# A change to a kernel

A Trainium2 kernel in raw Bass. Each change is traced through the code before it is run; then its result is given, and at the end why.

## The inputs

From the reference program:

~~~python
D_MODEL = 1024
BATCH = 1
SEQ = 256
DEPTH = 1
HEAD_DIM = 64
N_HEADS_DIL = 8
N_HEADS_MOBA = 8
N_HEADS_SELF = N_HEADS_DIL + N_HEADS_MOBA
DIL_WIDTH = N_HEADS_DIL * HEAD_DIM
MOBA_WIDTH = N_HEADS_MOBA * HEAD_DIM
MIX_WIDTH = DIL_WIDTH + MOBA_WIDTH
DILATION_PAIRS = ((128, 1), (512, 4), (2048, 16))
MOBA_BLOCK = 256
MOBA_TOPK = 3
MOBA_QCHUNK = 16
N_BUCKETS = 32
MAX_DISTANCE = 2048
N_MEM = 256
N_HEADS_MEM = 4
HEAD_DIM_MEM = D_MODEL // N_HEADS_MEM
D_FF = 2816
CONV_WIDTH = 3
EPS = 1e-6
NEG_INF = -1e30
DEPTH_2 = 2
GRID_W = 64
CTX_LEN = 256
N_Q_HEADS = 8
N_KV_HEADS = 2
GQA_GROUP = N_Q_HEADS // N_KV_HEADS
HEAD_DIM_2 = 128
ATTN_WIDTH = N_Q_HEADS * HEAD_DIM_2
KV_WIDTH = N_KV_HEADS * HEAD_DIM_2
ROPE_THETA = 10000.0
ROPE_FREQS = HEAD_DIM_2 // 4
Q_BLOCK = 128
ATTN_SCALE = 1.0 / math.sqrt(HEAD_DIM_2)
GMLP_WIDTH = D_MODEL
GMLP_GROUPS = 4
GMLP_GROUP_DIM = GMLP_WIDTH // GMLP_GROUPS
CHUNK = 128
CONV_WIDTH_2 = D_MODEL
CONV_KERNEL = 31
N_BRANCHES = 3
def setup_inputs(seed=0):
    out = dict(first_inputs(seed))
    for name, value in second_inputs(seed + 1).items():
        if name != "x":
            out[name + "_2"] = value
    return out
def setup_inputs(seed=0):
    import zlib
    import numpy as np
    out = dict(_drawn_inputs(seed))
    spreads = {}
    factors = {'g_out_dil': 4.975,
     'g_out_moba': 4.935,
     'g_cross': 8.0,
     'g_mem': 8.0,
     'g_ffn': 4.575,
     'conv_b': 6.783,
     'ctx_2': 2.95,
     'q_norm_g_2': 8.0,
     'k_norm_g_2': 8.0,
     'conv_b_2': 7.782,
     'conv_norm_b_2': 8.0}
    for name, (base, spread) in spreads.items():
        noise = np.random.default_rng([zlib.crc32(name.encode()), seed]).standard_normal(out[name].shape)
        drawn = base * np.exp(spread * noise) if base else spread * noise
        out[name] = __import__('jax').numpy.asarray(drawn.astype(out[name].dtype))
    for name, factor in factors.items():
        out[name] = (out[name] * factor).astype(out[name].dtype)
    return out
~~~

## The kernel

This version passes the check below. Parts that the changes do not touch are left out, as marked.

~~~python
import math
from contextlib import ExitStack
import numpy as np
import concourse.bass as bass
from concourse import mybir
F32 = mybir.dt.float32
F32R = mybir.dt.float32r
I32 = mybir.dt.int32
ALU = mybir.AluOpType
ACT = mybir.ActivationFunctionType
AX = mybir.AxisListType
P = 128
S = 256
D = 1024
KT = D // P
NQ = 4
NW = 512
# ... lines 18 to 25 left out
GRID_W, ROPE_THETA = 64, 10000.0
HD2, QH, KVH = 128, 8, 2
Q_OFF, K_OFF = 0, 1024
GU_OFF, GV_OFF, CG_OFF, GATE_OFF = 1536, 2560, 3584, 5632
TAPS2, PAD2 = 31, 15
GELU_A, GELU_B = 0.7978845608028654, 0.044715
LAYERS = 2
class Step:
    def __init__(self, kind, after=None, **args):
        self.kind, self.after = kind, after or {}
        self.of = args.get("of")
        self.l, self.s, self.h, self.g = args.get("l"), args.get("s"), args.get("h"), args.get("g")
        self.c, self.j, self.half = args.get("c"), args.get("j"), args.get("half")
        self.res, self.xn, self.src, self.dst = args.get("res"), args.get("xn"), args.get("src"), args.get("dst")
        self.slot, self.own, self.out = args.get("slot"), args.get("own"), args.get("out")
        self.scale, self.shift, self.imm, self.banks = (args.get(k) for k in ("scale", "shift", "imm", "banks"))
        self.ready, self.wait, self.tab, self.tk = (args.get(k) for k in ("ready", "wait", "tab", "tk"))
        self.rq, self.rk, self.gv, self.gu = (args.get(k) for k in ("rq", "rk", "gv", "gu"))
# ... lines 44 to 49 stand in the diff
def toeplitz_constants():
    d = np.arange(384) - (P - 1)
    n = np.maximum(d, 0)
    exact = N_BUCKETS // 2
# ... lines 54 to 63 left out
def rope_constants():
    freqs = HD2 // 4
    row = np.repeat(np.arange(S // GRID_W), GRID_W).astype(np.float32)
    col = np.tile(np.arange(GRID_W), S // GRID_W).astype(np.float32)
# ... lines 68 to 71 left out
def make_plan():
    jobs = []
    def job(evac, w, n0, typ, slot, k0=0, nk=KT, n=NW, ready=None, **args):
        units = [[0, 1], [2, 3], [4, 5], [6, 7]] if nk == 8 else [[0, 1], [2, 3], [4], [5]]
        jb = Step("job", evac=evac, w=w, n0=n0, typ=typ, slot=slot, k0=k0, nk=nk, cols=n, units=units,
                             ready=ready or {}, aux=[[], [], [], []], **args)
        jobs.append(jb)
        return jb
    def put(jb, q, kind, **args):
        p = Step(kind, **args)
        jb.aux[q].append(p)
        return p
# ... lines 84 to 87 left out
    def transposed(jb, q, src, slot, ready, scale=None, shift=None, imm=1.0, banks=(0, 1, 2, 3)):
        return put(jb, q, "T", src=src, slot=slot, scale=scale, shift=shift, imm=imm, banks=banks,
                   after={"pe": ready})
    ada = [dict(l=l, c=c) for l in range(LAYERS) for c in range(6 * D // NW)]
    n_ada = [0]
    def ada_job():
        a = ada[n_ada[0]]
        n_ada[0] += 1
        return job("ada", f"ada{a['l']}", a["c"] * NW, "C", None, l=a["l"], c=a["c"], ready={0: [("pp_c4", None, 0, 1)]})
# ... lines 97 to 103 stand in the diff
    put(j_qa, 1, "pp_c")
# ... lines 105 to 111 stand in the diff
    j_va.after = {"act": [("pp_cols2", None, 0, 1)]}
    j_qb = job("cp", "w_in", 1536, "W", 0, ready=u, dst=("RA", 0))
    j_qb.after = {"act": [("t_pe", t_m, 4, 4)]}
    j_kb = job("cp", "w_in", 2048, "W", 0, ready=u, dst=("RA", 1))
    j_vb = job("cp", "w_in", 2560, "A", 0, ready=u, dst=("Yc", 1))
    a3 = ada_job()
    um = quarters(t_m)
    j_km0 = job("cp", "w_kv", 0, "W", 1, ready=um, dst=("TT", 0))
# ... lines 120 to 126 stand in the diff
    last = None
    for g in range(8):
        h = hosts[g]
# ... lines 130 to 133 left out
    put(j_km1, 1, "ynS", half=0)
    put(j_vm0, 1, "ynM", half=0)
    put(j_vm1, 1, "ynL", slot=2, half=0)
    put(j_vm1, 3, "ynS", half=1)
    put(a5, 0, "ynM", half=1)
    put(a5, 2, "ynL", slot=2, half=1)
    y_ready = {0: [("yn_lo", None, 0, 1)], 2: [("yn_lo", None, 0, 2)]}
    j_o0 = job("res", "w_out", 0, "A", 2, ready=y_ready, res="x")
    ada_job()
    j_o1 = job("res", "w_out", 512, "A", 2, res="x")
# ... lines 144 to 150 stand in the diff
    mh = [ada_job() for _ in range(5)]
    mas = []
    for h in range(HEADS_MEM):
        m = put(mh[h], 0, "ma", h=h, slot=1, ready=[("cp_done", j_q1, 1, 1)])
        put(mh[h], 3, "maT", of=m)
        put(mh[h + 1], 1, "maV", of=m)
        mas.append(m)
    j_mo0 = job("res", "w_o", 0, "A", 1, ready={q: [("ma_lo", mas[q], 1, 1)] for q in range(4)}, res="x")
    j_mo1 = job("res", "w_o", 512, "A", 1, res="x")
    put(mh[4], 3, "ctx_load", after={"pool": [("ma_pv", mas[3], 1, 1)]})
    t_f = cross_norm(32, ada_job(), j_mo1)
    def gate_up(c):
        n = min(NW, FF1 - c * NW)
        slot = 1 + (c // 2) % 2
# ... lines 165 to 168 left out
    def down(k, ups, nk):
        r = {0: [("up_lo", ups[0], 1, 1)], 2: [("up_lo", ups[1], 1, 1)]}
        jbs = []
        for n in range(2):
            jbs.append(job("res", "w_down", n * NW, "A", 1 + k % 2, k0=k * KT, nk=nk, ready=r, res="x"))
            ada_job()
        return jbs
    def mods(jb, jt, l, s):
        m = put(jb, 0, "modfin", l=l, s=s)
        put(jt, 0, "modT", of=m)
# ... lines 179 to 181 left out
    d0 = down(0, ups[0:2], 8)
    ups += [gate_up(c) for c in range(4, 6)]
    d1 = down(1, ups[2:4], 8)
# ... lines 185 to 191 stand in the diff
    CONV_PE_AT = [(name, q) for name in ("gate2", "gate3", "branch2") for q in range(3)]
    def mixer(l, s, t_h, slots, tab=None, kvc=None):
        w = f"win{l}"
        own = 2 if s == "x" else 0
        h_, a_, b_ = slots
# ... lines 197 to 200 left out
        ga0 = add("ga0", "glu_a", w, CG_OFF, "W", h_, half=0, ready=quarters(t_h))
        gg0 = add("gg0", "glu_g", w, CG_OFF + D, "W", h_, half=0, of=ga0)
# ... lines 203 to 205 left out
        ga1 = add("ga1", "glu_a", w, CG_OFF + NW, "W", h_, half=1)
        gg1 = add("gg1", "glu_g", w, CG_OFF + D + NW, "W", h_, half=1, of=ga1)
        gv = [add(f"gv{c}", "gelu", w, GV_OFF + c * NW, "A", h_, dst=("RA", c)) for c in range(2)]
        gu = [add(f"gu{c}", "gelu", w, GU_OFF + c * NW, "A", h_, dst=("RB", c)) for c in range(2)]
        gates, branches = [], []
# ... lines 211 to 220 left out
        if kvc:
            rkc = put(ga0, 0, "rk", of=kvc, s="c", tab=tab)
            tkc = put(ga0, 3, "tk", of=rkc, own=0)
            ga0.after = {"act": [("tk_pe", tkc, 1, 1)]}
# ... lines 225 to 228 left out
        put(gv[0], 0, "gb", src=("gmlp_g", l))
        if (l, s) != (0, "x"):
            put(kv, 2, "wsT", l=l)
        kv.after = {"act": [("gl_o", gg0, 1, 1)]}
        rk = put(q0, 0, "rk", of=kv, s=s, tab=tab)
        q0.after = {"act": [("rk_done", rk, 1, 1)]}
# ... lines 235 to 241 stand in the diff
        hosts = [ga1, gg1, gv[0], gv[1], gu[0], gu[1], gates[0], gates[1], ba[0]]
        at, tq = [], [tq0]
        for h in range(QH + 1):
# ... lines 245 to 248 left out
            if h < QH:
                p = put(hosts[h], 0 if h else 2, "at", h=h, s=s, own=own, l=l, slot=a_, tk=tk, rq=tq[h // 4])
# ... lines 251 to 255 left out
            if h < QH:
# ... lines 257 to 259 left out
                    put(hosts[h], 3, "atS", of=p)
                at.append(p)
            if h == 2:
                tq.append(put(gv[0], 3, "tq", of=rq1, banks=(0, 1)))
# ... lines 264 to 272 stand in the diff
        bg[0].ready = bg[1].ready = quarters(t_g)
        gates[0].after = {"act": [("gl_o", gg1, 1, 1)]}
        cv0 = [put(kv, 0, "conv0", half=0, l=l, job=gg0), put(gv[1], 2, "conv0", half=1, l=l, job=gg1)]
        pe_taps = range(TAPS2 - len(CONV_PE_AT), TAPS2)
        ops = [(half, tap) for half in range(2) for tap in range(1, TAPS2) if half == 0 or tap not in pe_taps]
# ... lines 278 to 282 left out
        for name, n in zip(CONV_NAMES, CONV_AT[s]):
            for q in range(NQ):
                for half, tap in ops[n * q // NQ:n * (q + 1) // NQ]:
                    put(J[name], q, "conv", half=half, l=l, of=cv0[half], taps=[tap])
            ops = ops[n:]
# ... lines 288 to 294 stand in the diff
        wo[0].ready = {q: [lo_of(t1 if q < 2 else t2, q + 1)] for q in range(NQ)}
        wo[0].after = {"dve": [("ln_lo", lo[1], 1, 1)]}
# ... lines 297 to 302 stand in the diff
        i_, o1, o2 = slots
        f1, f2 = [], []
        def up2(c):
            f1.append(f10 if f10 and c == 0 else job("relu2", f"ff1{l}", c * NW, "W", i_, c=c, out=(o1, o2)[(c // 2) % 2], ready=quarters(t)))
        def dn(k):
            rr = {0: [("r2_lo", f1[2 * k], 1, 1)], 2: [("r2_lo", f1[2 * k + 1], 1, 1)]}
            for n in range(2):
                f2.append(job("acc0" if k == 0 else "accy" if k == 3 else "acc", f"ff2{l}", n * NW, "A", (o1, o2)[k % 2], k0=k * KT, ready=rr, j=n))
                f2[-1].first_of, f2[-1].before = f2[n], f2[max(0, len(f2) - 3)]
# ... lines 312 to 325 left out
    fin = Step("final", after={"act": [("res_done", d2[1], 1, 1)], "dve": [("res_done", d2[1], 1, 1)]})
    J["ga0"].aux[2].insert(0, fin)
    t = ffn(0, "c", ada_job(), wo[1], 0)
    f1, f2 = mlp_jobs(0, "c", t, (0, 1, 2))
    t_next = prenorm(f2[4], 0, f2[5], 0, 0, "x", 0, "RA", 0, [("fin_x", None, 0, 1)])
    last_f2 = f2[-1]
    J, wo = mixer(0, "x", t_next, (0, 1, 2))
    po_c = Step("po", res="c", wait=last_f2)
    J["ga0"].aux[0].insert(0, po_c)
    t = ffn(0, "x", ada_job(), wo[1], 0)
    f1, f2 = mlp_jobs(0, "x", t, (0, 1, 2))
    mods(f1[4], f1[5], 1, "c")
    mods(f2[2], f2[3], 1, "x")
    t_c1 = prenorm(f2[4], 0, f2[5], 0, 1, "c", 0, "RA", 0, po=po_c)
# ... lines 340 to 345 stand in the diff
    t = ffn(1, "x", f10, wo[1], 1, (0, 0, 0))
    f1, f2 = mlp_jobs(1, "x", t, (1, 0, 2), f10)
    tail = [Step("po", res="x", wait=f2[-1])]
    count = {}
    frees = dict(cp="cp_done", q="q_cp", kv="kv_cp", res="res_done", gelu="ge_out", glu_a="gl_a", glu_g="gl_th",
# ... lines 351 to 353 left out
    def number(x, kind):
        x.n = count.get(kind, 0)
        count[kind] = x.n + 1
    def use(p, banks, after):
        p.bank_free = {b: bank[b] for b in banks if b in bank}
        for b in banks:
            bank[b] = after
    gb_reader, gb_count, conv_ops = None, 0, 0
    for jb in jobs + [None]:
# ... lines 363 to 442 left out
    for i, jb in enumerate(jobs):
        jb.i = i
        jb.two_back = jobs[i - 2] if i >= 2 else None
# ... lines 446 to 458 left out
def value(e):
    name, x, per, i = e
    return i if x is None else x.n * per + i
def build(nc, A, out):
    jobs, tail = make_plan()
    with ExitStack() as ctx:
        def sb(name, shape, dt=F32):
            return ctx.enter_context(nc.sbuf_tensor(name, shape, dt))
        sem = {n: ctx.enter_context(nc.semaphore(n)) for n in SEMS}
# ... lines 468 to 478 left out
        RA, RB = sb("RA", [P, 2 * D]), sb("RB", [P, 2 * D])
# ... lines 480 to 487 left out
        ident, ones = sb("ident", [P, P]), sb("ones", [P, P])
        C1, C2, CW = sb("C1", [P, P]), sb("C2", [P, 88]), sb("CW", [P, LAYERS, TAPS2 * KT])
# ... lines 490 to 497 left out
        st = sb("st", [P, 16, 16])
# ... lines 499 to 501 left out
        aps = ctx.enter_context(nc.psum_tensor("aps", [P, 4, NW], F32))
        mod_dram = nc.dram_tensor("mod_dram", [LAYERS, 4, 6 * D], F32)
        grow_dram = nc.dram_tensor("grow_dram", [LAYERS, 2, 2, D], F32)
        toep_dram = nc.dram_tensor("toep_dram", [HEADS1, 384], F32)
        flat = {"RA": RA, "RB": RB, "qT": qT, "Yc": Yc, "xres": res["x"], "cres": res["c"]}
        def rows(t):
            return t[:, :].rearrange("p (m d) -> p m d", m=2)
# ... lines 509 to 517 left out
        def column(spec, kt):
# ... lines 519 to 522 left out
            _, l, s, which = spec
# ... lines 524 to 527 left out
        def wait(eng, *events):
            for e in events:
                eng.wait_ge(sem[e[0]], value(e))
        def ev(name, x, per=1, i=1):
            return (name, x, per, i)
# ... lines 533 to 542 left out
        def t_step(p, b):
            if len(p.banks) == 4:
                return 1
            return 1 if b in (0, 3) else 3
        block = ctx.enter_context(nc.Block())
        @block.sync
        def _(sp):
            def load(dst, src, name):
                sp.dma_start(dst, src).then_inc(sem[name], 16)
# ... lines 552 to 562 left out
            sp.dma_start(out[0].rearrange("(m p) d -> p m d", p=P), rows(res["x"])).then_inc(sem["out_st"], 16)
            sp.wait_ge(sem["out_st"], 16)
        @block.gpsimd
        def _(pool):
            def load(dst, src, name):
                pool.dma_start(dst, src).then_inc(sem[name], 16)
            pool.memset(ident[:], 0.0).then_inc(sem["ident_ready"], 1)
# ... lines 570 to 600 left out
            def bias_load(g):
                src = bass.AP(tensor=toep_dram, offset=g * 4 * 384, ap=[[1, P], [384, 4], [1, S]])
# ... lines 603 to 608 left out
            def ctx_load(p):
                wait(pool, *p.after["pool"])
# ... lines 611 to 629 left out
            def gb(p):
                if p.free:
                    wait(pool, p.free)
                if p.src[0] == "g_final":
                    src = A["g_final"]
                elif p.src[0] == "gmlp_g":
                    src = A["gmlp_norm_g"][p.src[1]]
                else:
                    _, l, s, k = p.src
                    src = grow_dram.ap()[l, 1 if s == "c" else 0, k]
# ... lines 640 to 652 left out
            stages = dict(wsT=ws_load, toep=toep, ba=ba, ctx_load=ctx_load, modfin=modfin, modT=mod_t, gb=gb, tab=tab)
# ... lines 654 to 662 left out
        def _(pe):
# ... lines 664 to 667 left out
            def pp_c(p):
                free(p)
                pe.wait_ge(sem["c_in"], 32)
                nc.tensor.transpose(aps[:, 3, 0:16], PR[0:16, 6, :], ident[0:16, 0:16]).then_inc(sem["pp_pc"], 1)
            def pp(p):
# ... lines 673 to 675 left out
                nc.tensor.transpose(aps[:, 0, 0:P], PR[:, 0, :], ident[:]).then_inc(sem["pp_pe"], 1)
            def pp2(p):
                free(p)
                pe.wait_ge(sem["pr_in2"], 16 * 16)
                nc.tensor.transpose(aps[:, 0, 0:88], PR[0:88, 1, :], ident[0:88, 0:88])
                for i in range(4):
                    t = nc.tensor.transpose(aps[:, 1 + i // 2, 124 * (i % 2):124 * (i % 2) + 124], PR[0:124, 2 + i, :],
                                            ident[0:124, 0:124])
                t.then_inc(sem["pp_pe2"], 1)
            def toep(p):
                free(p)
# ... lines 687 to 702 stand in the diff
                q_, k_ = (qT[:, 0:4 * S], qT[:, 4 * S:8 * S]) if p.g < 4 else (RA[:, 0:4 * S], RA[:, 4 * S:8 * S])
                c = (p.g % 4) * S
                for hh in range(2):
                    r = slice(HD1 * hh, HD1 * hh + HD1)
# ... lines 707 to 709 left out
            def baT(p):
                free(p)
                for hh in range(2):
                    wait(pe, ev("ba_pn", p.of, 2, hh + 1))
                    for k in range(3):
                        t = nc.tensor.transpose(aps[:, 2 + hh, k * P:(k + 1) * P], Pb[:, hh, k * P:(k + 1) * P], ident[:])
# ... lines 716 to 727 left out
            def yn_sum(p):
                pe.wait_ge(sem["ones_ready"], 1)
                pe.wait_ge(sem["yn_sq"], p.half + 1)
# ... lines 731 to 760 left out
            def mod_t(p):
                free(p)
                wait(pe, ev("mf_sum", p.of))
                nc.tensor.transpose(aps[:, 3, 0:48], MF[:, 0, :], ident[0:48, 0:48]).then_inc(sem["mf_pe"], 1)
            def tq(p):
# ... lines 766 to 783 left out
            def at(p):
                wait(pe, ev("tk_cp", p.tk), ev("tq_cp", p.rq))
                kv = p.h // (QH // KVH)
                for m in range(2):
                    wait(pe, p.bank_free[m])
# ... lines 789 to 815 left out
            def spatial(p):
                wait(pe, ev("gn_done", p.of))
                g_ = rows(RA)
                for g in range(4):
                    wait(pe, p.bank_free[g])
# ... lines 821 to 845 left out
            def ln_var(p):
                free(p)
                wait(pe, ev("ln_sq", p.of))
                ln_sum(p, RB, 3).then_inc(sem["ln_vs"], 1)
            stages = dict(pp_c=pp_c, pp=pp, pp2=pp2, toep=toep, T=T, ba=ba, baT=baT, baV=baV, ynM=yn_sum, ma=ma, maT=maT, maV=maV,
# ... lines 851 to 888 left out
        def _(act):
            A_ = nc.scalar.activation
            steps = [0]
            def link(ins):
                steps[0] += 1
                ins.then_inc(sem["act_step"], 1)
                act.wait_ge(sem["act_step"], steps[0])
            def squares(src, junk, line, name):
                for m in range(2):
                    A_(junk[:, m, :], src[:, m, :], ACT.Square, accum_out=st[:, line, m:m + 1]).then_inc(sem[name], 1)
            def pn_stat(p):
                wait(act, *p.after["act"])
                x, junk = rows(res[p.res]), rows(flat[p.xn])
                for m in range(2):
                    if p.po:
                        wait(act, ev("po_x", p.po, 2, m + 1))
                    A_(junk[:, m, :], x[:, m, :], ACT.Square, accum_out=st[:, p.n % 2, m:m + 1]).then_inc(sem["pn_ss"], 1)
            def final(p):
                wait(act, *p.after["act"])
                squares(rows(res["x"]), rows(RB), 4, "fin_ss")
            def T(p):
                if p.scale:
                    wait(act, ("pp_cols", None, 0, 1) if p.scale[0] == "C1" else ("mf_c", None, 0, MODS[p.scale[1:3]] + 1))
                for b in p.banks:
                    wait(act, ev("t_pe", p, 4, b + 1))
                    if p.scale:
                        for i in range(2):
                            k = 2 * b + i
                            t = A_(ohi[:, p.slot, k, :], aps[:, b, i * S:(i + 1) * S], ACT.Identity,
                                   scale=column(p.scale, k), bias=column(p.shift, k) if p.shift else 0.0)
                    else:
                        t = A_(ohi[:, p.slot, 2 * b:2 * b + 2, :], tiles(bank(b), 2), ACT.Copy, scale=p.imm)
                    t.then_inc(sem["t_hi"], t_step(p, b))
            def pp_c(p):
                act.wait_ge(sem["pp_pc"], 1)
                A_(csb[:, 0, :], aps[:, 3, 0:16], ACT.Tanh, scale=0.5).then_inc(sem["pp_th"], 1)
            def ba(p):
                d0 = 16 + (p.n % 2) * 16
                for hh in range(2):
                    wait(act, ev("ba_nm", p, 2, hh + 1))
                    for m in range(2):
                        x = Pb[:, hh, 0:P] if m == 0 else Pb[:, hh, P:3 * P]
                        t = A_(x, x, ACT.Exp, bias=den[:, d0 + 2 * hh + m:d0 + 2 * hh + m + 1],
                               accum_out=den[:, d0 + 4 + 2 * hh + m:d0 + 5 + 2 * hh + m])
# ... lines 933 to 939 left out
            def baV(p):
                wait(act, ev("ba_pv", p.of))
                A_(RB[:, p.of.g * S:(p.of.g + 1) * S], aps[:, 0, 0:S], ACT.Copy).then_inc(sem["ba_y"], 1)
            def yn_squares(p):
                y = RB[:, p.half * 4 * S:(p.half + 1) * 4 * S]
                act.wait_ge(sem["ba_y"], 4 * (p.half + 1))
# ... lines 946 to 949 left out
                A_(AB[:], y, ACT.Square).then_inc(sem["yn_sq"], 1)
            def yn_hi(p):
                y = RB[:, p.half * 4 * S:(p.half + 1) * 4 * S]
                act.wait_ge(sem["yn_y"], p.half + 1)
                A_(ohi[:, p.slot, 4 * p.half:4 * p.half + 4, :], tiles(y, 4), ACT.Copy).then_inc(sem["yn_hi"], 1)
# ... lines 955 to 968 left out
            def maV(p):
                wait(act, ev("ma_pv", p.of))
                A_(ohi[:, p.of.slot, 2 * p.of.h:2 * p.of.h + 2, :], tiles(bank(2), 2), ACT.Copy).then_inc(sem["ma_hi"], 1)
# ... lines 972 to 974 left out
            def tq(p):
# ... lines 976 to 982 left out
            def atE(p):
# ... lines 984 to 989 left out
                for m in range(2):
                    u = (p.h // 4) * 8 + m * 4 + p.h % 4
                    A_(Pb[:, m, 0:nk], aps[:, m, 0:nk], ACT.Exp, scale=st[:, 3, u:u + 1],
                       bias=den[:, d0 + 2 + m:d0 + 3 + m], accum_out=den[:, d0 + 4 + m:d0 + 5 + m]).then_inc(sem["at_p"], 1)
            def atS(p):
# ... lines 995 to 998 left out
                for m in range(2):
                    t = A_(Pb[:, m, 0:nk], Pb[:, m, 0:nk], ACT.Identity, scale=den[:, d0 + 6 + m:d0 + 7 + m], bias=0.0)
# ... lines 1001 to 1005 left out
                    act.wait_ge(sem["at_pv"], p.n)
                A_(PTb[:, 0:nk], aps[:, 2:4, :].rearrange("p a b -> p (a b)")[:, 0:nk], ACT.Copy).then_inc(sem["at_pt"], 1)
            def atH(p):
                wait(act, ev("at_pv", p.of))
                A_(ohi[:, p.of.slot, p.of.h, :], aps[:, 2, 0:S], ACT.Copy).then_inc(sem["at_hi"], 1)
            def gv_sq(p):
                wait(act, ev("ge_out", p.gv[1]))
                squares(rows(RA), rows(RB), 6, "gn_ss")
            def conv0(p):
                wait(act, ev("gl_o", p.job))
                for k in range(4 * p.half, 4 * p.half + 4):
                    t = A_(Yc[:, k * S:(k + 1) * S], GLP[:, k, 0:S], ACT.Identity, scale=CW[:, p.l, k:k + 1],
                           bias=C2[:, 44 * p.l + 32 + k:44 * p.l + 33 + k])
                t.then_inc(sem["cv_first"], 1)
            def diag(p):
# ... lines 1021 to 1023 left out
                for i in range(4):
                    t = A_(Pb[:, p.n % 2, i * P:(i + 1) * P], ident[:], ACT.Copy,
                           scale=CW[:, p.l, p.tap * KT + 4 + i:p.tap * KT + 5 + i])
                t.then_inc(sem["dg_ready"], 1)
            def ln_mu(p):
                wait(act, ev("ln_d", p), p.rb_free)
                A_(RB[:], Yc[:], ACT.Square).then_inc(sem["ln_sq"], 1)
            def ln_out(p):
                wait(act, ev("ln_n", p.of))
                half = slice(p.half * 4 * S, (p.half + 1) * 4 * S)
# ... lines 1034 to 1038 left out
                A_(RB[:, half], Yc[:, half], ACT.Tanh, scale=0.5).then_inc(sem["ln_th"], 1)
                wait(act, ev("ln_r", p))
                A_(ohi[:, p.slot, 4 * p.half:4 * p.half + 4, :], tiles(RB[:, half], 4), ACT.Copy,
                   scale=0.5).then_inc(sem["ln_hi"], 1)
            stages = dict(pn_stat=pn_stat, final=final, T=T, pp_c=pp_c, ba=ba, baT=baT, baV=baV, ynS=yn_squares, ynL=yn_hi, ma=ma,
                          maT=maT, maV=maV, wsT=wsT_, tq=tq, tk=tk, atE=atE, atS=atS, atT=atT, atH=atH, gv_sq=gv_sq,
                          conv0=conv0, diag=diag, ln_mu=ln_mu, ln_out=ln_out)
            LATE = ("conv0", "diag")
# ... lines 1047 to 1055 left out
            def q_rows(jb, g):
                A_(rows(RA)[:, :, jb.c * NW:(jb.c + 1) * NW], tiles(g, 2), ACT.Copy)
                A_(TT[:, 0, :], g, ACT.Square).then_inc(sem["q_cp"], 1)
            def kv_rows(jb, g):
# ... lines 1060 to 1062 left out
                A_(tiles(AB[:, 2 * S:4 * S], 2), gt[:, :, 0:S], ACT.Square).then_inc(sem["kv_cp"], 1)
            def gelu(jb, g):
                link(A_(TT[:, 0, :], g, ACT.Square))
                A_(TT[:, 0, :], TT[:, 0, :], ACT.Copy, scale=GELU_A * GELU_B, bias=GELU_A).then_inc(sem["ge_sq"], 1)
            def gelu_tanh(jb, g):
                wait(act, ev("ge_z", jb))
                A_(TT[:, 1, :], TT[:, 0, :], ACT.Tanh).then_inc(sem["ge_t"], 1)
            def glu_a(jb, g):
                A_(AB[:], g, ACT.Copy).then_inc(sem["gl_a"], 1)
            def glu_g(jb, g):
                A_(TT[:, 1, :], g, ACT.Tanh, scale=0.5).then_inc(sem["gl_th"], 1)
            def gate(jb, g):
                A_(AB[:] if jb.n % 2 == 0 else TT[:, 1, :], g, ACT.Tanh, scale=0.5).then_inc(sem["ga_th"], 1)
# ... lines 1076 to 1085 left out
            def acc0(jb, g):
                A_(rows(RB)[:, :, jb.j * NW:(jb.j + 1) * NW], tiles(g, 2), ACT.Copy).then_inc(sem["ac_cp"], 1)
            def sum_squares(jb, src):
                for m in range(2):
                    A_(Pb[:, m, :], src[:, m, :], ACT.Square,
                       accum_out=st[:, 5, 2 * jb.j + m:2 * jb.j + m + 1]).then_inc(sem["y_sq"], 1)
# ... lines 1092 to 1104 left out
            def cgate_tanh(jb, g):
                n = jb.cols // P
                wait(act, ev("cg_v", jb))
                A_(TT[:, 1, 0:n * S], Yc[:, 0:n * S], ACT.Tanh, scale=0.5).then_inc(sem["cg_t"], 1)
            def up(jb, g):
# ... lines 1110 to 1112 left out
                A_(ohi[:, jb.out, k:k + n, :], tiles(TT[:, 0, 0:n * S], n), ACT.Copy, scale=0.5).then_inc(sem["up_hi"], 1)
# ... lines 1114 to 1130 left out
            for jb in jobs + [None]:
# ... lines 1132 to 1134 left out
                for q in range(NQ):
# ... lines 1136 to 1138 left out
                    if q == NQ - 1 and jb.evac in evacs:
                        act.wait_ge(used[NQ - 1], jb.i + 1)
                        wait(act, *jb.after.get("act", []))
# ... lines 1142 to 1151 left out
        def _(dve):
            tt, ts, stt = nc.vector.tensor_tensor, nc.vector.tensor_scalar, nc.vector.scalar_tensor_tensor
            steps = [0]
            conv_ops = [0]
            def link(ins):
                steps[0] += 1
                ins.then_inc(sem["dve_step"], 1)
                dve.wait_ge(sem["dve_step"], steps[0])
            def f32(x):
                return x.bitcast(F32)
            def rsqrt(y, x, t):
                link(ts(t.bitcast(I32), x.bitcast(I32), 1, None, ALU.logical_shift_right))
                link(ts(y.bitcast(I32), t.bitcast(I32), -1.0, MAGIC, ALU.mult, ALU.add))
                for _ in range(3):
                    link(tt(t, y, y, ALU.mult))
                    link(stt(t, t, -0.5, x, ALU.mult, ALU.mult))
                    link(stt(y, t, 1.5, y, ALU.add, ALU.mult))
            def rms(line, n, scale, out_scale=None):
                a = st[:, line, 0:n]
                w = st[:, 7 + line, :]
                link(ts(a, a, scale, EPS, ALU.mult, ALU.add))
                rsqrt(w[:, 0:n], a, w[:, 8:8 + n])
                if out_scale:
                    link(ts(w[:, 0:n], w[:, 0:n], out_scale, None, ALU.mult))
                return w
            def pn_stat(p):
                wait(dve, *p.after["dve"])
                if p.po:
                    wait(dve, ev("po_x", p.po, 2, 2))
                wait(dve, ev("pn_ss", p, 2, 2))
# ... lines 1182 to 1189 stand in the diff
                w = rms(4, 2, 1.0 / D)
                dve.wait_ge(sem["gb_in"], 16 * p.gb)
                x = rows(res["x"])
# ... lines 1193 to 1195 left out
            def po(p):
                wait(dve, p.wait.free)
                dve.wait_ge(sem["y_sq"], 4 * (p.n + 1))
                link(tt(st[:, 5, 0:2], st[:, 5, 0:2], st[:, 5, 2:4], ALU.add))
                w = rms(5, 2, 1.0 / D)
                x, y = rows(res[p.res]), rows(RB)
                if p.n and p.res == "x":
                    dve.wait_ge(sem["po_x"], 2 * p.n)
                for m in range(2):
                    stt(x[:, m, :], y[:, m, :], w[:, m:m + 1], x[:, m, :], ALU.mult, ALU.add).then_inc(sem["po_x"], 1)
            def T(p):
                if p.scale:
                    wait(dve, ("pp_cols", None, 0, 1) if p.scale[0] == "C1" else ("mf_c", None, 0, MODS[p.scale[1:3]] + 1))
                for b in p.banks:
# ... lines 1210 to 1225 left out
                    t.then_inc(sem["t_lo"], t_step(p, b))
            def pp_c(p):
# ... lines 1228 to 1232 left out
                tt(chi[:, :, 2:4], c, f32(chi[:, :, 0:2]), ALU.subtract).then_inc(sem["pp_c4"], 1)
            def pp(p):
                dve.wait_ge(sem["pp_pe"], 1)
                nc.vector.tensor_copy(C1[:], aps[:, 0, 0:P]).then_inc(sem["pp_cols"], 1)
# ... lines 1237 to 1243 left out
            def toep(p):
                dve.wait_ge(sem["tp_pe"], 1)
                tt(TR, aps[0:HEADS1, 3, 0:384], MSK, ALU.add).then_inc(sem["tp_r"], 1)
# ... lines 1247 to 1271 left out
            def yn_scale(p):
                rs, x, t_ = GB[:, 0:S], GB[:, S:2 * S], GB[:, 2 * S:3 * S]
                dve.wait_ge(sem["yn_ss"], p.half + 1)
                dve.wait_ge(sem["tp_st"], 16)
                ts(x, aps[:, 2, 0:S], 2.0, EPS, ALU.mult, ALU.add).then_inc(sem["yn_ms"], 1)
                dve.wait_ge(sem["yn_ms"], p.half + 1)
# ... lines 1278 to 1282 left out
            def yn_lo(p):
                wait(dve, ("yn_y", None, 0, p.half + 1), ("yn_hi", None, 0, p.half + 1))
# ... lines 1285 to 1287 left out
            def ma(p):
# ... lines 1289 to 1291 left out
                ts(den[:, d0 + 2:d0 + 4], den[:, d0:d0 + 2], HD_MEM ** -0.5, None, ALU.mult).then_inc(sem["ma_nm"], 1)
# ... lines 1293 to 1302 left out
            def modfin(p):
                dve.wait_ge(sem["mf_in"], 80 * (p.n + 1))
                link(tt(MF[:, 0, :], MF[:, 0, :], MF[:, 1, :], ALU.add))
                tt(MF[:, 0, :], MF[:, 0, :], MF[:, 2, :], ALU.add).then_inc(sem["mf_sum"], 1)
            def mod_t(p):
# ... lines 1308 to 1315 left out
                tt(MF[:, 3, :], MF[:, 3, :], MF[:, 0, :], ALU.mult).then_inc(sem["mf_r"], 1)
# ... lines 1317 to 1367 left out
            def at(p):
# ... lines 1369 to 1372 left out
                link(nc.vector.tensor_reduce(den[:, d0:d0 + 2], aps[:, 0:2, 0:nk], AX.X, ALU.max, negate=True))
                tt(den[:, d0 + 2:d0 + 4], den[:, d0:d0 + 2], st[:, 3, u:u + 5:4], ALU.mult).then_inc(sem["at_nb"], 1)
# ... lines 1375 to 1377 left out
                wait(dve, ev("at_p", p, 2, 2))
                nc.vector.reciprocal(den[:, d0 + 6:d0 + 8], den[:, d0 + 4:d0 + 6]).then_inc(sem["at_r"], 1)
            def atL(p):
                wait(dve, ev("at_hi", p.of))
                tt(olo[:, p.of.slot, p.of.h, :], aps[:, 2, 0:S], f32(ohi[:, p.of.slot, p.of.h, :]),
                   ALU.subtract).then_inc(sem["at_lo"], 1)
            def gv_norm(p):
                wait(dve, ev("gn_ss", p, 2, 2))
                w = rms(6, 2, 0.25 / D, 0.5)
                dve.wait_ge(sem["gb_in"], 16 * p.gb)
                x = rows(RA)
                for m in range(2):
                    t = stt(x[:, m, :], x[:, m, :], w[:, m:m + 1], GB[:], ALU.mult, ALU.mult)
                t.then_inc(sem["gn_done"], 1)
            def spatial(p):
                wait(dve, ev("ge_out", p.gu[1]))
                x = rows(RB)
# ... lines 1395 to 1414 left out
            def ln_mu(p):
                wait(dve, ev("ln_mean", p))
                y = tiles(Yc[:], KT)
                tt(y, y, aps[:, 2, 0:S].unsqueeze(1).to_broadcast([P, KT, S]), ALU.subtract).then_inc(sem["ln_d"], 1)
            def ln_var(p):
# ... lines 1420 to 1424 left out
                tt(y, y, r.unsqueeze(1).to_broadcast([P, KT, S]), ALU.mult).then_inc(sem["ln_n"], 1)
            def ln_out(p):
                half, ks = slice(p.half * 4 * S, (p.half + 1) * 4 * S), slice(4 * p.half, 4 * p.half + 4)
                wait(dve, ev("ln_th", p))
                stt(RB[:, half], RB[:, half], 1.0, Yc[:, half], ALU.add, ALU.mult).then_inc(sem["ln_r"], 1)
# ... lines 1430 to 1432 left out
            stages = dict(pn_stat=pn_stat, final=final, po=po, T=T, pp_c=pp_c, pp=pp, pp2=pp2, toep=toep, ba=ba, ynM=yn_scale, ynL=yn_lo, ma=ma,
                          maV=maV, modfin=modfin, modT=mod_t, rope=rope, rq=rq, rk=rk, at=at, atR=atR, atL=atL, gv_norm=gv_norm, spatial=spatial,
                          conv=conv, diag_add=diag_add, ln_mu=ln_mu, ln_var=ln_var, ln_out=ln_out)
            LATE = ("conv", "ynM", "diag_add", "rq", "rk", "gv_norm", "final")
            def res_add(jb, g):
# ... lines 1438 to 1441 left out
                tt(x, x, tiles(g, 2), ALU.add).then_inc(sem["res_done"], 1)
            def gelu(jb, g):
                t0 = TT[:, 0, :]
                wait(dve, ev("ge_sq", jb))
                tt(t0, t0, g, ALU.mult).then_inc(sem["ge_z"], 1)
            def gelu_out(jb, g):
                wait(dve, ev("ge_t", jb))
                stt(rows(flat[jb.dst[0]])[:, :, jb.dst[1] * NW:(jb.dst[1] + 1) * NW], tiles(TT[:, 1, :], 2), 1.0, tiles(g, 2),
                    ALU.add, ALU.mult).then_inc(sem["ge_out"], 1)
# ... lines 1451 to 1454 left out
            def branch(jb, g):
# ... lines 1456 to 1461 left out
                else:
                    link(stt(tiles(TT[:, 0, :], 2), gt, 1.0, tiles(g, 2), ALU.add, ALU.mult))
                    dve.wait_ge(sem["br_out"], jb.n)
                    tt(x, x, tiles(TT[:, 0, :], 2), ALU.add).then_inc(sem["br_out"], 1)
            def relu2(jb, g):
                t_ = TT[:, jb.n % 2, :]
                wait(dve, ev("r2_relu", jb))
                tt(t_, t_, t_, ALU.mult).then_inc(sem["r2_sq"], 1)
            def relu2_lo(jb, g):
# ... lines 1471 to 1473 left out
                tt(olo[:, jb.out, k:k + 4, :], tiles(t_, 4), f32(ohi[:, jb.out, k:k + 4, :]), ALU.subtract).then_inc(sem["r2_lo"], 1)
            def acc(jb, g):
# ... lines 1476 to 1479 left out
                y = rows(RB)[:, :, jb.j * NW:(jb.j + 1) * NW]
                tt(y, y, tiles(g, 2), ALU.add).then_inc(sem["ac_add"], 1)
            def gain(jb, src):
                j = slice(jb.j * NW, (jb.j + 1) * NW)
                dve.wait_ge(sem["gb_in"], 16 * jb.gb)
                for m in range(2):
# ... lines 1486 to 1491 stand in the diff
                dve.wait_ge(used[NQ - 1], jb.i + 1)
                y = rows(RB)[:, :, jb.j * NW:(jb.j + 1) * NW]
                wait(dve, ("ac_add", jb.before, 1, 1))
                tt(y, y, tiles(g, 2), ALU.add).then_inc(sem["y_add"], 1)
                dve.wait_ge(sem["y_add"], jb.n + 1)
                gain(jb, y)
            def cgate(jb, g):
                n = jb.cols // P
                wait(dve, ev("cg_cp", jb))
                for tap in (2, 1, 0):
                    for i in range(n):
                        k = 4 * jb.c + i
                        y, x = Yc[:, i * S:(i + 1) * S], GLP[:, i, PAD2 - 2 + tap:PAD2 - 2 + tap + S]
                        w = C1[:, 62 + tap * NT1 + k:63 + tap * NT1 + k]
# ... lines 1506 to 1516 left out
            def up(jb, g):
# ... lines 1518 to 1521 left out
                tt(t0, AB[:, 0:n * S], g[:, 0:n * S], ALU.mult).then_inc(sem["up_mul"], 1)
# ... lines 1523 to 1531 left out
            def split(jb, q):
                dve.wait_ge(hi_done[q], jb.i + 1)
                tt(part(wlo, jb, q), part(raw, jb, q), f32(part(whi, jb, q)), ALU.subtract).then_inc(lo_done[q], 1)
            link(nc.vector.memset(MF[:, :, :].rearrange("p a b -> p (a b)"), 1.0))
            link(nc.vector.memset(chi[:, :, :].rearrange("p a b -> p (a b)").bitcast(F32), 0.0))
            for q in range(NQ):
                for p in jobs[0].first[q]:
                    stages[p.kind](p)
                split(jobs[0], q)
            for jb in jobs + [None]:
                if jb is None:
                    po(tail[0])
                    break
# ... lines 1545 to 1551 stand in the diff
                        evacs[jb.evac](jb, psum_job(jb))
                    if nxt:
                        split(nxt, q)
                    if q == NQ - 1 and jb.evac in second:
                        second[jb.evac](jb, psum_job(jb))
                    for p in jb.aux[q]:
                        if p.kind in LATE:
                            stages[p.kind](p)
# ... lines 1560 to 1564 left out
def views(t):
    A = {k: t[k] for k in ("rel_bias", "g_final", "onehot", "mask", "cos2", "sinpm")}
# ... lines 1567 to 1591 left out
~~~

## The check

Each version is built for the chip and then run in the instruction-level simulator with its race detector on. The run must end, and the outputs must be finite and agree with the reference within bounds. A version can fail by a data race, a semaphore race, a deadlock, NaN or inf, wrong values, a read of memory that it has not written, or a refusal by the build. The simulator fills memory that was never written with NaN and refuses most reads of bytes that still belong to an earlier tile.

## Change 1, to the kernel above

~~~diff
--- before.py
+++ after.py
@@ -44,6 +44,7 @@
         self.job, self.taps, self.rb_free = (args.get(k) for k in ("job", "taps", "rb_free"))
         self.tap, self.last = args.get("tap"), args.get("last")
         self.po = args.get("po")
+        self.then = []
         self.gate, self.first = args.get("gate"), args.get("first")
         self.evac, self.w, self.n0, self.typ = (args.get(k) for k in ("evac", "w", "n0", "typ"))
         self.k0, self.nk, self.cols, self.units, self.aux = (args.get(k) for k in ("k0", "nk", "cols", "units", "aux"))
@@ -97,7 +98,7 @@
     j_qa = job("cp", "w_in", 0, "W", 0, dst=("qT", 0))
     st_x = put(j_qa, 0, "pn_stat", res="x", xn="RB", after={"act": [("x_in", None, 0, 16)], "dve": [("x_in", None, 0, 16)]})
     put(j_qa, 0, "pp")
-    t_x = transposed(j_qa, 0, "RB", 0, [("pn_xn", st_x, 1, 1)], scale=("C1", 0))
+    t_x = transposed(j_qa, 0, "RB", 0, [("pn_xn", st_x, 2, 2)], scale=("C1", 0))
     u = quarters(t_x)
     j_qa.ready = u
     j_qa.first, j_qa.aux[0] = [j_qa.aux[0][:1], [], j_qa.aux[0][1:], []], []
@@ -105,7 +106,7 @@
     j_ka = job("cp", "w_in", 512, "W", 0, ready=u, dst=("qT", 1))
     st_m = put(j_ka, 0, "pn_stat", res="c", xn="RA", after={"act": [("m_in", None, 0, 16)], "dve": [("m_in", None, 0, 16)]})
     put(j_ka, 1, "toep")
-    t_m = transposed(j_ka, 3, "RA", 1, [("pn_xn", st_m, 1, 1)], scale=("C1", 8))
+    t_m = transposed(j_ka, 3, "RA", 1, [("pn_xn", st_m, 2, 2)], scale=("C1", 8))
     ada_job()
     j_va = job("cp", "w_in", 1024, "A", 0, ready=u, dst=("Yc", 0))
     put(j_va, 1, "pp2")
@@ -120,7 +121,7 @@
     j_km1 = job("cp", "w_kv", 512, "W", 1, ready=um, dst=("TT", 1))
     a4 = ada_job()
     j_vm0 = job("cp", "w_kv", 1024, "A", 1, ready=um, dst=("cres", 0))
-    j_vm0.after = {"act": [("pn_xn", st_m, 1, 1)]}
+    j_vm0.after = {"act": [("pn_xn", st_m, 2, 2)]}
     j_vm1 = job("cp", "w_kv", 1536, "A", 1, ready=um, dst=("cres", 1))
     hosts = [j_qb, j_kb, j_vb, a3, j_km0, j_km1, j_vm0, j_vm1]
     srcs = {0: [("cp_done", j_va, 1, 1)], 1: [("cp_done", j_vb, 1, 1)]}
@@ -144,7 +145,7 @@
     def cross_norm(col, jb, wait_job):
         st = put(jb, 0, "pn_stat", res="x", xn="RB",
                  after={"act": [("res_done", wait_job, 1, 1)], "dve": []})
-        return transposed(jb, 2, "RB", 0, [("pn_xn", st, 1, 1)], scale=("C1", col))
+        return transposed(jb, 2, "RB", 0, [("pn_xn", st, 2, 2)], scale=("C1", col))
     t_c = cross_norm(24, ada_job(), j_o1)
     j_q0 = job("cp", "w_q", 0, "W", 0, ready=quarters(t_c), dst=("qT", 0))
     j_q1 = job("cp", "w_q", 512, "W", 0, dst=("qT", 1))
@@ -185,7 +186,7 @@
     d2 = down(2, ups[4:6], 6)
     def prenorm(jb, q, jt, qt, l, s, which, xn, slot, wait=(), po=None):
         st = put(jb, q, "pn_stat", res=s, xn=xn, after={"act": wait, "dve": wait}, po=po)
-        return transposed(jt, qt, xn, slot, [("pn_xn", st, 1, 1)], scale=("gs", l, s, which), shift=("sh", l, s, which))
+        return transposed(jt, qt, xn, slot, [("pn_xn", st, 2, 2)], scale=("gs", l, s, which), shift=("sh", l, s, which))
     CONV_NAMES = ["kv", "q0", "q1", "ga1", "gg1", "gv0", "gv1", "gu0", "gu1", "gate0", "gate1", "branch0", "branch1", "gate2",
                   "gate3", "branch2"]
     CONV_AT = {"x": [2, 1, 0, 2, 0, 3, 3, 0, 3, 4, 4, 5, 6, 6, 6, 6], "c": [2, 2, 0, 2, 0, 2, 2, 0, 2, 3, 4, 6, 7, 6, 7, 6]}
@@ -235,7 +236,7 @@
         tk = put(q1, 2, "tk", of=rk, own=own)
         rq0 = put(q1, 0, "rq", of=q0, s=s, tab=tab)
         q1.after = {"act": [("rq_done", rq0, 1, 1)]}
-        tq0 = put(ga1, 0, "tq", of=rq0, banks=(0, 1))
+        tq0 = put(ga1, 1, "tq", of=rq0, banks=(0, 1))
         rq1 = put(gg1, 0, "rq", of=q1, s=s, tab=tab)
         ga1.after = {"act": [("tk_pe", tk, 1, 1)]}
         gg1.after = {"act": [("rq_done", rq1, 1, 1)]}
@@ -264,9 +265,9 @@
         ba[0].ready = ba[1].ready = {q: [("at_lo", at[2 * q + 1], 1, 1)] for q in range(NQ)}
         for c in range(2):
             gv[c].after = {"dve": [("tq_pe", tq[c], 1, 1)]}
-        put(gu[0], 0, "gv_sq", gv=gv)
-        gvn = put(gu[0], 1, "gv_norm")
-        put(gu[1], 0, "gb", src=("grow", l, s, 0))
+        put(gates[0], 0, "gv_sq", gv=gv)
+        gvn = put(gates[0], 1, "gv_norm")
+        put(gates[1], 0, "gb", src=("grow", l, s, 0))
         sp = put(ba[0], 3, "spatial", l=l, of=gvn, gu=gu)
         ba[0].after = {"dve": [("sp_done", sp, 1, 1)]}
         t_g = transposed(ba[1], 2, "RB", b_, [("sp_done", sp, 1, 1)], imm=0.5)
@@ -288,7 +289,7 @@
         put(bg[1], 0, "diag_add", of=dg)
         lm = put(gates[4], 0, "ln_mu", l=l, rb_free=("t_pe", t_g, 4, 4))
         put(gates[4], 3, "ln_var", of=lm)
-        lo = [put(gates[5], 1 + 2 * h, "ln_out", of=lm, l=l, slot=b_, half=h) for h in range(2)]
+        lo = [put(gates[5], 2 * h, "ln_out", of=lm, l=l, slot=b_, half=h) for h in range(2)]
         co[0].ready = co[1].ready = {0: [("ln_lo", lo[0], 1, 1)], 2: [("ln_lo", lo[1], 1, 1)]}
         t1 = transposed(co[1], 2, "RA", a_, [("br_out", co[0], 1, 1)], imm=0.5, banks=(0, 1))
         t2 = transposed(wo[0], 1, "RA", a_, [("br_out", co[1], 1, 1)], imm=0.5, banks=(2, 3))
@@ -297,6 +298,7 @@
         return J, wo
     def ffn(l, s, host, wait, slot, qs=(0, 1, 2)):
         po = put(host, qs[0], "po", res=s, wait=wait)
+        wait.then.append(po)
         put(host, qs[0], "gb", src=("grow", l, s, 1))
         return prenorm(host, qs[1], host, qs[2], l, s, 1, "RB", slot, po=po)
     def mlp_jobs(l, s, t, slots, f10=None):
@@ -340,6 +342,7 @@
     kvc = job("kv", "win1", K_OFF, "A", 0, ready=quarters(t_c1), own=0)
     tab = put(f2[6], 0, "tab", l=1, s="x")
     po = put(kvc, 0, "po", res="x", wait=f2[-1])
+    f2[-1].then.append(po)
     t_next = prenorm(kvc, 1, kvc, 3, 1, "x", 0, "RB", 1, po=po)
     J, wo = mixer(1, "x", t_next, (1, 0, 2), tab, kvc)
     f10 = job("relu2", "ff11", 0, "W", 1, c=0, out=0)
@@ -687,16 +690,17 @@
                 pe.wait_ge(sem["rb_in"], 48)
                 mm(aps[0:HEADS1, 3, 0:384], tabT[:], OH, start=True, stop=True).then_inc(sem["tp_pe"], 1)
             def T(p):
-                wait(pe, *p.after["pe"])
                 src = rows(flat[p.src])
-                for b in p.banks:
-                    if b in p.bank_free:
+                for m, b in [(0, b) for b in p.banks] + [(1, b) for b in p.banks]:
+                    for name, x, per, i in p.after["pe"]:
+                        wait(pe, ev(name, x, 2, m + 1) if name == "pn_xn" else ev(name, x, per, i))
+                    if m == 0 and b in p.bank_free:
                         wait(pe, p.bank_free[b])
                     for i in range(2):
-                        for m in range(2):
-                            t = nc.tensor.transpose(aps[:, b, i * S + m * P:i * S + m * P + P],
-                                                    src[:, m, (2 * b + i) * P:(2 * b + i + 1) * P], ident[:])
-                    t.then_inc(sem["t_pe"], t_step(p, b))
+                        t = nc.tensor.transpose(aps[:, b, i * S + m * P:i * S + m * P + P],
+                                                src[:, m, (2 * b + i) * P:(2 * b + i + 1) * P], ident[:])
+                    if m:
+                        t.then_inc(sem["t_pe"], t_step(p, b))
             def ba(p):
                 free(p)
                 wait(pe, *p.ready)
@@ -1182,8 +1186,7 @@
                 w = rms(p.n % 2, 2, 1.0 / D)
                 x, y = rows(res[p.res]), rows(flat[p.xn])
                 for m in range(2):
-                    t = ts(y[:, m, :], x[:, m, :], w[:, m:m + 1], None, ALU.mult)
-                t.then_inc(sem["pn_xn"], 1)
+                    ts(y[:, m, :], x[:, m, :], w[:, m:m + 1], None, ALU.mult).then_inc(sem["pn_xn"], 1)
             def final(p):
                 wait(dve, *p.after["dve"])
                 dve.wait_ge(sem["fin_ss"], 2)
@@ -1486,6 +1489,8 @@
                     dve.wait_ge(sem["y_sq"], 2 * jb.y + m + 1)
                     t = tt(rows(RB)[:, m, j], src[:, m, :], GB[:, j], ALU.mult)
                 t.then_inc(sem["y_cp"], 1)
+                for p in jb.then:
+                    po(p)
             def ycp(jb, g):
                 gain(jb, tiles(g, 2))
             def accy(jb, g):
@@ -1545,7 +1550,7 @@
                 nxt = jobs[jb.i + 1] if jb.i + 1 < len(jobs) else None
                 for q in range(NQ):
                     for p in jb.aux[q]:
-                        if p.kind in stages and p.kind not in LATE:
+                        if p.kind in stages and p.kind not in LATE and not (p.kind == "po" and p in p.wait.then):
                             stages[p.kind](p)
                     if q == NQ - 1 and jb.evac in evacs:
                         wait(dve, *jb.after.get("dve", []))
~~~

### Trace

1. The diff, in order.
- `Step` gains `then = []`.
- Six `transposed` or `after` tuples for `pn_xn` go from (1, 1) to (2, 2): `t_x`, `t_m`, `j_vm0.after`, `cross_norm`, `prenorm`.
- `tq0` moves from quarter 0 to quarter 1 of `ga1` (banks 0 and 1).
- `gv_sq` and `gv_norm` move from `gu[0]` to `gates[0]`. The `grow` `gb` moves from `gu[1]` to `gates[1]`. These touch RA, RB, st line 6 and GB.
- `ln_out` moves from quarters 1, 3 to 0, 2 of `gates[5]`.
- `ffn` and the `kvc` part append their `po` to the `then` of the job it waits on.
- PE `T` runs all banks for m=0, then all banks for m=1.
- DVE `pn_stat` increments `pn_xn` once per row half.
- `gain` runs the `po` steps in `jb.then`, and the main loop skips those.

2. `pn_xn` counts. Before, one increment came per step. Now there are two, so step n ends at 2n+2. With `value` giving `x.n * per + i`, (2, 2) gives 2, 4, 6 for n = 0, 1, 2. In `T`, `ev(name, x, 2, m + 1)` gives 2n+1, then 2n+2. Each half of xn is written by the instruction whose increment is awaited. Every printed use was converted; uses in the left-out lines cannot be judged.

3. PE `T`. Does splitting by m break a bank? For four banks the order is (0,0), (0,1), (0,2), (0,3), (1,0), and so on to (1,3). `bank_free` is awaited on the m=0 pass, before the first write to each bank. `t_pe` rises only `if m`, after both i of that bank, in the same bank order, by the same `t_step` amounts: 1, 1, 1, 1, or 1, 3, or 3, 1. The Trainium skill's PSUM page states that PSUM writes land in issue order, so the m=0 tiles are down when the m=1 increment fires. The tiles are disjoint columns at `i*S + m*P` and nothing accumulates, so a transpose clearing bits costs no data. ACT and DVE read a bank only after `t_pe`, so no collision arises. The other events, `br_out` and `sp_done`, are awaited with their old values. This closes.

4. `po` in `gain`. Could it wait for something DVE issues later? `po` waits `p.wait.free`, `y_sq` at `4 * (p.n + 1)`, and its own earlier `po_x`. In `gain`, the last wait is `2 * jb.y + m + 1`; for the second job of pair n, jb.y = 2n+1 and m = 1, giving 4n+4, the same count. The `y_cp` increment is issued just before `po`. No new dependency appears. Its x write reaches `pn_stat` through `po_x`. `po_c` and the tail step are in no `then` list, so they still run once. The skip test `p in p.wait.then` covers the moved ones. The order of `po` steps is kept.

5. `tq0` in quarter 1 of `ga1`. The first `at` (h=0) sits in quarter 2 (`0 if h else 2`) and waits `tq_cp`, so `tq0` still precedes it on every engine. `gv[0].after` waits `tq_pe` before RA is overwritten. The printed lines close this.

6. `ln_out` at quarters 0 and 2 of `gates[5]`. `ln_var` is in quarter 3 of `gates[4]`, one job earlier. ACT waits `ln_n`, DVE waits `ln_th`, and `co[0].ready` waits `ln_lo`. Order holds.

7. `gv_sq` at `gates[0]`. ACT code: `wait(act, ev("ge_out", p.gv[1]))`, then `squares(rows(RA), rows(RB), 6, "gn_ss")`. `squares` writes `junk[:, m, :]` for m = 0 and 1, so all 2048 columns of RB receive RA squared. Who else holds RB here?
`gu = [add(f"gu{c}", "gelu", ..., dst=("RB", c)) for c in range(2)]`: `gelu_out` of gu0 writes columns 0..511 of each row half, and gu1 writes 512..1023.
Previously the squares ran in quarter 0 of gu0, ahead of both writes, so RB was scratch. Jobs run in creation order, and `hosts` and `CONV_NAMES` both list gu0, gu1, gate0. At quarter 0 of `gates[0]`, gu0 and gu1 are already evacuated or being evacuated into RB.

8. Is there an order between DVE's `gelu_out` of gu1 and ACT's squares? ACT's last steps for gu1 are `gelu`, then `gelu_tanh`, which waits `ge_z` and increments `ge_t`. DVE's `gelu_out` waits `ge_t` and then writes RB, incrementing `ge_out`. ACT goes on to quarter 0 of `gates[0]`, where `gv_sq` waits only for gv[1]. In `ge_out` counts, if gv0, gv1, gu0, gu1 are numbers 0 to 3 of the first mixer, that wait is for 2, while gu1's write makes it 4. The wait was met long before. The engines run in parallel and synchronize only through semaphores, as the Trainium skill's architecture page states, so ACT may write RB while DVE writes it: two unordered writes to the same bytes.

9. Could another ACT wait order them? An attention step of head 6 placed ahead of `gv_sq` in quarter 0 might carry a wait on a later DVE increment; the `atE` placement is left out. `atS` for a head is shown in quarter 3. No printed line supplies such an order. Even with one, the squares would overwrite the finished gu values, and `spatial`, which waits `ge_out` of gu[1] and reads `rows(RB)`, would take RA squared in place of u: finite wrong values.

10. `gv_norm` and `gb`. `gv_norm` waits `gn_ss` and `gb_in`; the `grow` load follows it under `free`. RA stays unchanged until `gv_norm` rescales it, and `sp` in quarter 3 of `ba[0]` waits `gn_done`. These moves close.

11. Weighing. The counts, the T split and the hoisted `po` hold. The moved `gv_sq` does not: its scratch RB is live. The loss of gu is certain on every schedule, but the run should meet the unordered ACT and DVE writes to RB first, at the squares instruction under the race detector. The forecast is a data race on RB, with wrong values as the alternative if an unprinted wait orders the pair.

Verdict before the run: it fails with a data race (chance of passing: 3 in 100).

### Result

The version failed with a data race.

~~~text
RaceCondition: Single-core race (core 0)
WRITE(RB) without proper synchronization with prior op WRITE(RB) which is Activation instruction #504, but this WRITE is only synchronized with Activation instructions through #502.
Prior Instruction I-16442 : ACT Activation wait:S[ge_out]>=2 out=[dt.float32@RB_set:[[2048, 128], [1, 1024]], dt.float32@st_set+96:[[256, 128], [1, 1]]] in=[dt.float32@RA_set:[[2048, 128], [1, 1024]], 0, 1, 0] func=ActivationFunctionType.Square  update:S[gn_ss]++1
Current Instruction I-20415 : DVE TensorScalarPtr wait:S[ge_t]>=4 out=[dt.float32@RB_set+512:[[2048, 128], [1024, 2], [1, 512]]] in=[dt.float32@TT_set+1024:[[2048, 128], [1, 1024]], 1, dt.float32@gps_set:[[2048, 128], [1, 1024]]] op0=AluOpType.add reverse0=False op1=AluOpType.mult reverse1=False apply_transpose=False is_tensor_scalar_addr=False is_scalar_tensor_tensor=True is_tensor_tensor_scan=False negate_second_output=False  update:S[ge_out]++1
~~~

## Trying a fix

Steps 7 and 8 found this fault: I-16442 is `gv_sq`'s first square, filling RB row half 0 after `ge_out`>=2; I-20415 is gu1's `gelu_out` at RB+512. Its `ge_t`>=4 covers ACT through #502, not #504. The squares must precede both gu jobs' evacuation, since later they would erase u.

~~~diff
--- before.py
+++ after.py
@@ -266,5 +266,5 @@
         for c in range(2):
             gv[c].after = {"dve": [("tq_pe", tq[c], 1, 1)]}
-        put(gates[0], 0, "gv_sq", gv=gv)
+        put(gu[0], 0, "gv_sq", gv=gv)
         gvn = put(gates[0], 1, "gv_norm")
         put(gates[1], 0, "gb", src=("grow", l, s, 0))
~~~

In quarter 0 of `gu[0]` the squares precede both gu `Tanh` instructions on ACT, so the `ge_t` waits put both `gelu_out` writes after them. `gv_norm` stays in `gates[0]`, still waits `gn_ss`, and precedes the `grow` load in `gates[1]`; RA and st line 6 keep their values until then on the printed lines. The remaining risk is a fault of the moved `tq0`, `ln_out` or early `po` against unprinted lines, hidden so far by this stop. Chance of passing: 82 in 100.

The patched version passed the check.

The pass confirms that quarter 0 of `gu[0]` cures the fault, with `gv_norm` at `gates[0]` and the `grow` load at `gates[1]`; it does not prove each other hunk alone, and the patched version was not run on a chip. It gives up the later place of `gv_sq`. The cause's "must precede" holds only while RB is the scratch: squares written to a free buffer could stay later.

## Why change 1 failed

Engines are ordered only by semaphores, as the Trainium skill's architecture page states, and of its producer's own instructions a semaphore wait covers only those put before the increment.

In the kernel before change 1 the squares stood ahead of both gu tanhs on ACT, so the `ge_t` waits covered them.

A chip would be harmed: gu0's finished values are overwritten by squares of RA whichever way the raced pair falls, and `spatial` reads RB.

The trace in hindsight. The forecast was right, and steps 7 and 8 decided it.

Step 1 miscounts: "Six `transposed` or `after` tuples" should be five, the five that it names.

Step 11, "The loss of gu is certain on every schedule", holds only for gu0's columns 0..511 of each row half. In gu1's columns 512..1023 the outcome depends on the race: a gu1 write that lands after the squares survives.

Step 11, "at the squares instruction under the race detector": the check stopped at DVE's `gelu_out`, with the square as the prior instruction.

Step 9's doubt about an unprinted ACT wait is settled: none ordered this pair. Step 4 rested on a guess at the numbering of `jb.y`, and step 10 on an unprinted `free`. Step 5's "The printed lines close this" claims too much, because the bodies of `tq` on PE and ACT are left out. The moved `tq0`, the hoisted `po` and step 10's places for `gv_norm` and the `grow` `gb` remain in the patched version, which passed.

To carry over. When a step that uses a shared buffer as scratch is moved later in a job list, check who writes live data there between the old place and the new. Check also whether the later writer's semaphore wait still covers the moved instruction.
